# A change to a kernel

A Trainium2 kernel in Tile. Each change is traced through the code before it is run; then its result is given, and at the end why.

## The inputs

From the reference program:

~~~python
D_MODEL = 1024
BATCH = 1
SEQ = 256
DEPTH = 2
HEAD_DIM = 64
ROT_DIM = HEAD_DIM // 4
ROPE_THETA = 500000.0
BLOCK_Q = 128
NORM_EPS = 1e-6
N_EVEN = (DEPTH + 1) // 2
N_ODD = DEPTH // 2
A_HEADS = 8
A_KV_HEADS = 2
IDX_HEADS = 8
IDX_DIM = 32
IDX_ROT = IDX_DIM // 4
TOPK_MAX = 256
B_HEADS = 8
DILATED_PATTERNS = ((128, 1), (512, 4), (2048, 16))
EVEN_SPLITS = (A_HEADS * HEAD_DIM, A_KV_HEADS * HEAD_DIM, A_KV_HEADS * HEAD_DIM,
               IDX_HEADS * IDX_DIM, IDX_DIM, IDX_HEADS,
               B_HEADS * HEAD_DIM, B_HEADS * HEAD_DIM, B_HEADS * HEAD_DIM)
EVEN_IN = sum(EVEN_SPLITS)
EVEN_MIX = (A_HEADS + B_HEADS) * HEAD_DIM
C_HEADS = 8
C_NOPE = 64
C_ROPE = 32
C_V = 64
Q_LORA = 256
KV_LORA = 128
D_RNN = 512
RG_BLOCKS = 8
RG_BW = D_RNN // RG_BLOCKS
CONV_W = 4
RG_C = 8.0
ODD_SPLITS = (Q_LORA, KV_LORA, C_ROPE, D_RNN, D_RNN)
ODD_IN = sum(ODD_SPLITS)
ODD_MIX = C_HEADS * C_V + D_RNN
D_FF = 3584
N_EXPERTS = 8
TOP_K = 2
D_FF_EXPERT = 3584
~~~

The reference program's inputs, by name, type and shape:

~~~text
x: float32 [1, 256, 1024]
ev_norm_mix: float32 [1, 1024]
ev_w_in: float32 [1, 1024, 2600]
ev_w_out: float32 [1, 1024, 1024]
ev_norm_ffn: float32 [1, 1024]
ffn_w_gate: float32 [1, 1024, 3584]
ffn_w_up: float32 [1, 1024, 3584]
ffn_w_down: float32 [1, 3584, 1024]
od_norm_mix: float32 [1, 1024]
od_w_in: float32 [1, 1024, 1440]
mla_q_norm: float32 [1, 256]
mla_w_uq: float32 [1, 256, 768]
mla_kv_norm: float32 [1, 128]
mla_w_ukv: float32 [1, 128, 1024]
rg_conv_w: float32 [1, 4, 512]
rg_conv_b: float32 [1, 512]
rg_w_a: float32 [1, 8, 64, 64]
rg_b_a: float32 [1, 512]
rg_w_x: float32 [1, 8, 64, 64]
rg_b_x: float32 [1, 512]
rg_lambda: float32 [1, 512]
od_w_out: float32 [1, 1024, 1024]
od_norm_ffn: float32 [1, 1024]
moe_router: float32 [1, 1024, 8]
moe_w_gate: float32 [1, 8, 1024, 3584]
moe_w_up: float32 [1, 8, 1024, 3584]
moe_w_down: float32 [1, 8, 3584, 1024]
final_norm: float32 [1024]
~~~

## The kernel

This version passes the check below. Parts that the changes do not touch are left out, as marked.

~~~python
from contextlib import ExitStack
import numpy as np
import concourse.bass as bass
import concourse.tile as tile
from concourse import mybir
F32 = mybir.dt.float32
F32R = mybir.dt.float32r
BF16 = mybir.dt.bfloat16
I32 = mybir.dt.int32
AF = mybir.ActivationFunctionType
ALU = mybir.AluOpType
AXX = mybir.AxisListType.X
PSUM = bass.MemoryType.PSUM
P = 128
S = 256
NT = 2
D = 1024
KD = 8
# ... lines 19 to 27 left out
DEBUG = {}
# ... lines 29 to 39 left out
CE_W = _o
# ... lines 41 to 46 left out
SV = {}
# ... lines 48 to 50 left out
    SV[_n] = (_o, _o + _w)
    _o += _w
SV_W = _o
def trunk(tc, I, out):
    nc = tc.nc
    ctx = ExitStack()
    with ctx:
        glob = ctx.enter_context(tc.tile_pool(name="glob", bufs=1))
        tiny = ctx.enter_context(tc.tile_pool(name="tiny", bufs=2))
        rawp = ctx.enter_context(tc.tile_pool(name="rawp", bufs=6))
        wp = ctx.enter_context(tc.tile_pool(name="wp", bufs=4))
# ... lines 62 to 69 stand in the diff
        nc.scalar.dma_start(sv, I["sv"])
        cb = glob.tile([P, CB_W], BF16, name="cb")
        nc.scalar.dma_start(cb, I["cb"])
        def c_f(n):
            return cf[:, CF[n][0]:CF[n][1]]
        def c_b(n):
            return cb[:, CB[n][0]:CB[n][1]]
# ... lines 77 to 82 stand in the diff
        def pstile(w=512):
            return ps.tile([P, 512], F32, name="pst", tag="pst")[:, :w]
        def load(src, w):
            t = rawp.tile([P, 4096], F32, name="raw", tag="raw")
            nc.sync.dma_start(t[:, :w], src)
            return t
        def carve(*shapes):
            t = rawp.tile([P, 4096], F32, name="raw", tag="raw")
            o, r = 0, []
            for sh in shapes:
                n = int(np.prod(sh))
                a = t[:, o:o + n]
                o += n
                names = "abcd"[:len(sh)]
                if len(sh) > 1:
                    a = a.rearrange(f"p ({' '.join(names)}) -> p {' '.join(names)}",
                                    **{names[i]: sh[i] for i in range(1, len(sh))})
                r.append(a)
            return r
        def split(src, w):
            h = wp.tile([P, 1024], F32R, name="wH", tag="wH")
            l = wp.tile([P, 1024], F32R, name="wL", tag="wL")
# ... lines 105 to 107 left out
        class Direct:
            def chunk(self, src, widths):
                self.raw, self.at = load(src, sum(widths)), 0
# ... lines 111 to 113 left out
        class Stream:
            def __init__(self):
                self.plan, self.ready, self.made = [], [], 0
            def chunk(self, src, widths):
                o = 0
                for w in widths:
                    self.plan.append((src if o == 0 else None, sum(widths), o, w))
                    o += w
            def next(self, w):
                while len(self.ready) <= AHEAD and self.made < len(self.plan):
                    src, total, o, n = self.plan[self.made]
# ... lines 125 to 131 left out
        ws = Stream()
        for n, w in (("w_idx", 592), ("w_qa", 1024), ("w_kva", 1024), ("w_qb", 1024), ("w_kb", 1024), ("w_vb", 1024)):
            ws.chunk(I[n], [w] * (2 if n == "w_kva" else 4))
        for n in range(2):
            ws.chunk(I["w_eo"][n], [1024] * 4)
        for c in range(NC + 1):
            if c < NC:
                ws.chunk(I["f_gu"][2 * c], [1024] * 4)
                ws.chunk(I["f_gu"][2 * c + 1], [1024] * 4)
            if c > 0:
# ... lines 142 to 149 stand in the diff
            if j < NE * NC:
                ws.chunk(I["m_g"][j // NC, j % NC], [1024] * 4)
                ws.chunk(I["m_u"][j // NC, j % NC], [1024] * 4)
            if j > 0:
                ws.chunk(I["m_d"][(j - 1) // NC, (j - 1) % NC], [1024] * 4)
        def mm3(group, w):
            for o, a, b, st, sp in group:
                nc.tensor.matmul(o, a[0], b[0], start=st, stop=False)
                nc.tensor.matmul(o, a[w], b[1 - w], start=False, stop=False)
            for o, a, b, st, sp in group:
                nc.tensor.matmul(o, a[1 - w], b[w], start=False, stop=sp)
        def rsqrt_mean(ss, n, width):
            q = tiny.tile([P, n], F32, name="rq", tag=f"rq{n}")
            nc.vector.tensor_scalar(q, ss, 1.0 / width, EPS, op0=ALU.mult, op1=ALU.add)
            i1 = tiny.tile([P, n], I32, name="ri", tag=f"ri{n}")
            nc.vector.tensor_scalar(i1, q.bitcast(I32), 1, None, op0=ALU.logical_shift_right)
            y = tiny.tile([P, n], F32, name="ry", tag=f"ry{n}")
            nc.vector.tensor_scalar(y.bitcast(I32), i1, -1.0, float(0x5F3759DF), op0=ALU.mult, op1=ALU.add)
            qh = tiny.tile([P, n], F32, name="rh", tag=f"rh{n}")
            nc.vector.tensor_scalar(qh, q, -0.5, None, op0=ALU.mult)
            t = tiny.tile([P, n], F32, name="rt", tag=f"rt{n}")
            for _ in range(3):
                for j in range(n):
                    c = slice(j, j + 1)
                    nc.vector.scalar_tensor_tensor(t[:, c], y[:, c], qh[:, c], y[:, c], op0=ALU.mult, op1=ALU.mult)
                for j in range(n):
                    c = slice(j, j + 1)
                    nc.vector.scalar_tensor_tensor(y[:, c], t[:, c], 1.5, y[:, c], op0=ALU.add, op1=ALU.mult)
# ... lines 178 to 186 stand in the diff
                        nc.tensor.transpose(pt[:, k, tt * P:(tt + 1) * P], src(k0 + k, tt), idn)
                if gain is None:
                    nc.scalar.activation(H[:, k0:k0 + n, :], pt[:, :n, :], AF.Copy)
                    nc.vector.tensor_tensor(L[:, k0:k0 + n, :], pt[:, :n, :],
                                            H[:, k0:k0 + n, :].bitcast(F32), op=ALU.subtract)
                else:
                    for k in range(n):
                        g = gain[:, k0 + k:k0 + k + 1]
                        nc.scalar.activation(H[:, k0 + k, :], pt[:, k, :], AF.Copy, scale=g)
# ... lines 196 to 211 stand in the diff
            for tt in range(NT):
                dg = pool.tile([P, P], F32, name="dg", tag="dg", bufs=2)
                nc.vector.tensor_scalar(dg, idn, r[:, tt:tt + 1], None, op0=ALU.mult)
# ... lines 215 to 221 stand in the diff
                wH, wL = ws.next(kp * n)
                group = []
                for k in range(k0, k0 + kp):
                    m = slice((k - k0) * n, (k - k0 + 1) * n)
                    for tt in range(NT):
                        c = slice(tt * P, (tt + 1) * P)
# ... lines 228 to 245 stand in the diff
            ss = ss.rearrange("p (t w) -> p t w", t=NT)
            for tt in range(NT):
                a = pool.tile([P, nh, w], F32, name="rpa", tag="rpa", bufs=1)
                b = pool.tile([P, nh, w], F32, name="rpb", tag="rpb", bufs=1)
                x = t[:, tt, :, off:off + w]
                cB = cc[:, tt, None, :].to_broadcast([P, nh, w])
                s1 = ss[:, tt, None, 0:half].to_broadcast([P, nh, half])
                s2 = ss[:, tt, None, half:w].to_broadcast([P, nh, half])
                nc.vector.tensor_tensor(a, x, cB, op=ALU.mult)
                nc.vector.tensor_tensor(b[:, :, 0:half], x[:, :, half:w], s1, op=ALU.mult)
                nc.vector.tensor_tensor(b[:, :, half:w], x[:, :, 0:half], s2, op=ALU.mult)
                nc.vector.tensor_tensor(x, a, b, op=ALU.add)
        def attention(b, qT, kT, masks, va, cnt, o, pool, pairs=False):
# ... lines 259 to 287 left out
            nc.vector.reciprocal(rc, ov[:, :, 64])
            for a in range(2 if pairs else 1):
                n = 2 if pairs else 4
                h = slice(a * n, (a + 1) * n)
                nc.vector.tensor_tensor(o[:, a] if pairs else o, ov[:, h, 0:64],
                                        rc[:, h, None].to_broadcast([P, n, 64]), op=ALU.mult)
        def transposes(dst, blocks, rows=P):
            for i in range(0, len(blocks), 4):
                n = min(4, len(blocks) - i)
                tp = pstile()
# ... lines 298 to 317 stand in the diff
                def f(tt, p):
                    nc.scalar.activation(t[:, tt, :], p, AF.Copy, scale=scale[:, tt:tt + 1])
                return f
            proj_tok(296, hH, hL, copy_to(idx, rm))
            rope(idx[:, :, 0:288].rearrange("p t (h d) -> p t h d", d=32), 9, 32, 0, 4,
                 c_e("ccI"), c_e("ssI"), ew)
            ki4 = ev.tile([P, NT, 4, 32], F32, name="ki4")
            nc.vector.tensor_copy(ki4, idx[:, :, None, 256:288].to_broadcast([P, NT, 4, 32]))
            wi = tiny.tile([P, NT, 8], F32, name="wi", tag="wi")
            nc.vector.tensor_scalar(wi, idx[:, :, 288:296], 8.0 ** -0.5, None, op0=ALU.mult)
# ... lines 328 to 332 left out
            for b in range(NT):
                w = (b + 1) * P
                acc = ew.tile([P, S], F32, name="acc", tag="acc")
                cbias = c_e("cb")[:, S - w:S]
# ... lines 337 to 358 left out
                nc.vector.tensor_tensor(mb, mm, cbias, op=ALU.add)
                mA.append(mb)
            def ev_kv(tt, p):
                r = rm[:, tt:tt + 1]
                nc.scalar.activation(ka[:, tt, :], p[:, 0:128], AF.Copy, scale=r)
                nc.scalar.activation(vaA[:, tt, :, 0:64], p[:, 128:256].rearrange("p (n d) -> p n d", n=2), AF.Copy,
                                     scale=r)
            proj_tok(256, hH, hL, ev_kv)
            rope(qa.rearrange("p t (h d) -> p t h d", d=64), 8, 64, 0, 8, c_e("ccA"), c_e("ssA"), ew)
            rope(ka.rearrange("p t (h d) -> p t h d", d=64), 2, 64, 0, 8, c_e("ccA"), c_e("ssA"), ew)
# ... lines 369 to 375 stand in the diff
                       [qb[:, tt, a * P:(a + 1) * P] for a in range(4) for tt in range(NT)])
            proj_tok(512, hH, hL, copy_to(kb, rm))
            rope(kb.rearrange("p t (h d) -> p t h d", d=64), 8, 64, 0, 8, c_e("ccA"), c_e("ssA"), ew)
            transposes(kbT.rearrange("p a t -> p (a t)"),
                       [kb[:, tt, a * P:(a + 1) * P] for a in range(4) for tt in range(NT)])
            def ev_vb(tt, p):
                nc.scalar.activation(vaB[:, tt, :, 0:64], p.rearrange("p (n d) -> p n d", n=8), AF.Copy,
                                     scale=rm[:, tt:tt + 1])
            proj_tok(512, hH, hL, ev_vb)
            for b in range(NT):
                w = (b + 1) * P
                q = slice(b * P, (b + 1) * P)
                for n in range(2):
                    r = slice(n * 64, (n + 1) * 64)
                    ov = o[:, b, 0:512].rearrange("p (i n d) -> p i n d", n=2, d=64)[:, :, n, :]
                    attention(b, lambda h: qaT[r, h, q], lambda h: kaT[r, :], [(mA[b], 0, w)],
                              lambda h, st: vaA[:, st, n, :], None, ov, ew)
            for b in range(NT):
                q = slice(b * P, (b + 1) * P)
                mk = [(c_b("tri"), 0, P)] if b == 0 else [(c_b("mB"), 0, S)]
                for hg in range(2):
                    def hd(h):
                        return hg * 4 + (0, 2, 1, 3)[h]
                    def pr(h):
                        hh = hd(h)
                        return slice((hh % 2) * 64, (hh % 2) * 64 + 64), hh // 2
# ... lines 402 to 417 stand in the diff
                y.append(pb.tile([P, 2, 512], F32, name=f"y{tt}", tag="pbt"))
            def ff_down(c, aH, aL):
                for f in range(4):
                    wH, wL = ws.next(1024)
                    group = []
                    for tt in range(NT):
                        t = slice(tt * P, (tt + 1) * P)
                        for n in range(2):
                            m = slice(n * 512, (n + 1) * 512)
                            group.append((y[tt][:, n, :], (aH[:, f, t], aL[:, f, t]), (wH[:, m], wL[:, m]),
# ... lines 428 to 430 left out
            for c in range(NC):
                aH = fw.tile([P, 4, S], F32R, name="aH", tag="aH")
                aL = fw.tile([P, 4, S], F32R, name="aL", tag="aL")
                for f in range(4):
                    gu = pstile().rearrange("p (a t) -> p a t", a=2)
                    for j in range(2):
                        prod_ch(gu[:, j, :], hH, hL)
                    sg = fw.tile([P, S], F32, name="sg", tag="sg")
                    su = fw.tile([P, S], F32, name="su", tag="su")
                    nc.vector.tensor_tensor(sg, gu[:, 0, :], rb, op=ALU.mult)
                    nc.scalar.activation(sg, sg, AF.Silu)
                    nc.vector.tensor_tensor(su, gu[:, 1, :], rb, op=ALU.mult)
                    nc.vector.tensor_tensor(sg, sg, su, op=ALU.mult)
                    nc.scalar.activation(aH[:, f, :], sg, AF.Copy)
                    nc.vector.tensor_tensor(aL[:, f, :], sg, aH[:, f, :].bitcast(F32), op=ALU.subtract)
                if pend is not None:
# ... lines 447 to 470 stand in the diff
                    for f2 in range(2):
                        prod_ch(pt[:, f2, :], hH, hL)
                    evac(hf, pt)
            def ev_xr(hf, p):
                nc.vector.tensor_tensor(xr[:, hf * 2:hf * 2 + 2, 3:], p, rb[:, None, :].to_broadcast([P, 2, S]),
                                        op=ALU.mult)
# ... lines 477 to 485 stand in the diff
            nc.vector.tensor_scalar(ss2[:, :, 1:2], ss2[:, :, 1:2], 2.0, None, op0=ALU.mult)
            r2 = rsqrt_mean(ss2.rearrange("p t a -> p (t a)"), 4, 256)
            for tt in range(NT):
                nc.vector.tensor_scalar(cn[:, tt, 0:256], cq[:, tt, 0:256], r2[:, 2 * tt:2 * tt + 1], None, op0=ALU.mult)
# ... lines 490 to 499 stand in the diff
                uH, uL = ws.next(768)
                for tt in range(NT):
                    pt = pstile(384)
                    t = slice(tt * P, (tt + 1) * P)
                    mm3([(pt, (cH[:, k, t], cL[:, k, t]),
                          (uH[:, k * 384:(k + 1) * 384], uL[:, k * 384:(k + 1) * 384]), k == 0, k == 1)
                         for k in range(2)], 1)
                    nc.scalar.activation(qf[:, tt, hg * 4:hg * 4 + 4, :], pt.rearrange("p (h d) -> p h d", d=96),
                                         AF.Copy, scale=96.0 ** -0.5)
            uH, uL = ws.next(1024)
            for hg in range(2):
                for tt in range(NT):
                    pt = pstile()
                    t = slice(tt * P, (tt + 1) * P)
                    m = slice(hg * 512, (hg + 1) * 512)
                    mm3([(pt, (cH[:, 2, t], cL[:, 2, t]), (uH[:, m], uL[:, m]), True, True)], 1)
                    p4 = pt.rearrange("p (h d) -> p h d", d=128)
                    nc.scalar.activation(kf[:, tt, hg * 4:hg * 4 + 4, 0:64], p4[:, :, 0:64], AF.Copy)
                    nc.vector.tensor_copy(vC[:, tt, hg * 4:hg * 4 + 4, 0:64], p4[:, :, 64:128])
            rope(qf, 8, 96, 64, 16, c_f("ccM"), c_f("ssM"), ow)
# ... lines 520 to 564 stand in the diff
                    pt = pstile().rearrange("p (a t) -> p a t", a=2)
                    for a in range(2):
                        j = j2 * 2 + a
# ... lines 568 to 575 stand in the diff
            nc.vector.tensor_scalar(den, th, 1.0, None, op0=ALU.add)
            nc.vector.reciprocal(den, den)
            nc.vector.scalar_tensor_tensor(den.rearrange("p a t -> p (a t)"), th.rearrange("p a t -> p (a t)"), 0.5,
                                           den.rearrange("p a t -> p (a t)"), op0=ALU.mult, op1=ALU.mult)
            nc.scalar.activation(den, den, AF.Sqrt)
# ... lines 581 to 595 stand in the diff
                    ov = o[:, b, hg * 256:(hg + 1) * 256].rearrange("p (i d) -> p i d", d=64)
# ... lines 597 to 606 stand in the diff
            hnH = mo.tile([P, NT, D], F32R, name="hnH")
# ... lines 608 to 627 stand in the diff
                for k in range(KD):
                    nc.tensor.matmul(pt, hnT[:, k, tt * P:(tt + 1) * P], rt[:, k, :], start=k == 0, stop=k == KD - 1)
                nc.vector.tensor_scalar(lg[:, tt, 0:8], pt, rm[:, tt:tt + 1], None, op0=ALU.mult)
            for tt in range(NT):
                nc.vector.scalar_tensor_tensor(hn, xs[:, tt, :], rm[:, tt:tt + 1], gb, op0=ALU.mult, op1=ALU.mult)
                nc.scalar.activation(hnH[:, tt, :], hn, AF.Copy)
                nc.vector.tensor_tensor(hnL[:, tt, :], hn, hnH[:, tt, :].bitcast(F32), op=ALU.subtract)
            top = mo.tile([P, NT, 8], F32, name="top")
            wk = mo.tile([P, NT, 16], F32, name="wk")
            sel = mo.tile([P, NT, NE], F32, name="sel")
# ... lines 638 to 678 left out
            def gather(Se, n=2):
# ... lines 680 to 689 left out
                ST = mw.tile([P, 2, NT, P], F32R, name="ST", tag="ST")
# ... lines 691 to 696 left out
            def ffn_in(ws, xH, xL, between=None):
                gu = []
                for i in range(2):
# ... lines 700 to 702 left out
                    for k0 in range(0, KD, 2):
                        wH, wL = ws.next(1024)
# ... lines 705 to 712 left out
            def flip(h):
                tp = pstile().rearrange("p (f j) -> p f j", f=4)
                for f in range(4):
                    nc.tensor.transpose(tp[:, f, :], h[:, f * P:(f + 1) * P], idn)
                aH = mw.tile([P, 4, P], F32R, name="aH", tag="aH", bufs=1)
                aL = mw.tile([P, 4, P], F32R, name="aL", tag="aL", bufs=1)
                nc.scalar.activation(aH, tp, AF.Copy)
                nc.vector.tensor_tensor(aL, tp, aH.bitcast(F32), op=ALU.subtract)
                return aH, aL
            def ffn_out(ws, aH, aL, y, first, last):
                for f in range(4):
                    wH, wL = ws.next(1024)
                    mm3([(y[:, n, :], (aH[:, f, :], aL[:, f, :]),
# ... lines 726 to 733 stand in the diff
                return yH, yL
            def combine(yH, yL, gcol, ST):
                for tt in range(NT):
                    for n in range(2):
                        pt = pstile()
                        nc.tensor.matmul(pt, ST[:, tt, :], yH[:, n, :], start=True, stop=False)
                        nc.tensor.matmul(pt, ST[:, tt, :], yL[:, n, :], start=False, stop=True)
                        d = xs[:, tt, n * 512:(n + 1) * 512]
                        nc.vector.scalar_tensor_tensor(d, pt, gcol[:, tt, :], d, op0=ALU.mult, op1=ALU.add)
            cur = gather(onehot(posp[:, :, 0:2]))
            steps = [(e, c) for e in range(NE) for c in range(NC)]
            done = None
            prev = None
            for e, c in steps + [(NE, 0)]:
# ... lines 748 to 759 left out
                done = None
                if prev is not None:
                    _, pe_, pc, py, pST = prev
                    ffn_out(ws, *act["a"], py, pc == 0, pc == NC - 1)
                    if pc == NC - 1:
                        done = (*y_split(py), gate[:, :, pe_:pe_ + 1], pST)
# ... lines 766 to 769 left out
                if e + 1 < NE and e % 2 == 1:
                    if c == NC - 3:
                        Sn = onehot(posp[:, :, e + 1:e + 3])
# ... lines 773 to 781 stand in the diff
            cnt = nc.values_load(mci[0:1, 0:1], min_val=0, max_val=S)
            with tc.If(cnt > CAP):
                with tc.tile_pool(name="dr", bufs=1, space=bass.MemoryType.DRAM) as dr:
# ... lines 785 to 787 left out
                    with tc.For_i(0, NE, 1) as e:
                        re = mw.tile([P, NT, 2], F32, name="re", tag="re")
                        nc.sync.dma_start(re, rd[bass.ds(e, 1)].rearrange("a p t g -> (a p) t g"))
                        def w(n, c):
                            return I[n][bass.ds(e, 1), c].rearrange("a p n -> (a p) n")
                        (xH, xL, ST), = gather(onehot(re[:, :, 0:1], 1), 1)
                        y = pb.tile([P, 2, 512], F32, name="y", tag="pbt")
                        for c in range(NC):
                            dw = Direct()
                            def take():
                                dw.chunk(w("m_u", c), [1024] * 4)
                            dw.chunk(w("m_g", c), [1024] * 4)
                            h = ffn_in(dw, xH, xL, take)
# ... lines 801 to 814 stand in the diff
    inv = (1.0 / (np.float32(500000.0) ** (np.arange(half, dtype=np.float32) * np.float32(2.0 / rot)))).astype(np.float32)
    ang = (np.arange(S, dtype=np.float32)[:, None] * inv[None, :]).astype(np.float32)
    c, s = np.cos(ang.astype(np.float64)), np.sin(ang.astype(np.float64))
    cc = np.concatenate([c, c], 1).astype(np.float32).reshape(NT, P, rot).transpose(1, 0, 2).reshape(P, -1)
    ss = np.concatenate([-s, s], 1).astype(np.float32).reshape(NT, P, rot).transpose(1, 0, 2).reshape(P, -1)
    return cc, ss
def _consts():
    import ml_dtypes
    cf = np.zeros((P, CF_W), np.float32)
    ce = np.zeros((P, CE_W), np.float32)
# ... lines 825 to 834 left out
    for n, rot in (("A", 16), ("I", 8), ("M", 32)):
        cc, ss = _rope_table(rot)
# ... lines 837 to 848 left out
    return cf, ce, cb.astype(ml_dtypes.bfloat16)
def _layout(inp):
    g = {k: np.asarray(v) for k, v in inp.items()}
    def kt(w):
        k, n = w.shape
        return np.ascontiguousarray(w.reshape(k // P, P, n).transpose(1, 0, 2).reshape(P, -1))
    def ch(w):
        n = w.shape[1]
        return np.ascontiguousarray(
            w.reshape(KD, P, n // 512, 4, P).transpose(2, 1, 3, 0, 4).reshape(n // 512, P, 4096))
# ... lines 859 to 865 stand in the diff
    perm = [0, 4, 1, 5, 2, 6, 3, 7]
    A["w_idx"] = kt(np.concatenate([qi, ki, wi], 1))
    A["w_qa"] = kt(qa.reshape(D, 8, 64)[:, perm].reshape(D, 512))
    A["w_kva"] = kt(np.concatenate([ka, va], 1))
    A["w_qb"], A["w_kb"], A["w_vb"] = kt(qb), kt(kb), kt(vb)
    wo = g["ev_w_out"][0]
    wo = np.concatenate([wo[:512].reshape(8, 64, D)[perm].reshape(512, D), wo[512:]], 0)
    A["w_eo"] = np.stack([kt(wo[:, :512]), kt(wo[:, 512:])])
    gu = np.stack([ch(g["ffn_w_gate"][0]), ch(g["ffn_w_up"][0])], 1).reshape(NC, 2, P, 2, 2, 1024)
    A["f_gu"] = np.ascontiguousarray(gu.transpose(0, 3, 2, 4, 1, 5).reshape(2 * NC, P, 4096))
# ... lines 876 to 882 left out
    bd = np.zeros((P, 2, 4, P), np.float32)
# ... lines 884 to 891 left out
    sv = np.zeros((P, SV_W), np.float32)
# ... lines 893 to 904 left out
        A[n] = np.ascontiguousarray(
            g[k][0].reshape(NE, KD, P, NC, 512).transpose(0, 3, 2, 1, 4).reshape(NE, NC, P, 4096))
# ... lines 907 to 909 left out
def kernel(**inputs):
    import concourse.bacc as bacc
    from concourse.bass_utils import run_bass_kernel_spmd
    A = _layout(inputs)
    nc = bacc.Bacc("TRN2", target_bir_lowering=False, num_devices=1)
    I = {}
    arrays = {}
    for n, a in A.items():
        arrays["in_" + n] = np.ascontiguousarray(a)
        I[n] = nc.dram_tensor("in_" + n, a.shape, mybir.dt.from_np(a.dtype), kind="ExternalInput").ap()
# ... lines 920 to 924 left out
~~~

## The check

Each version is built for the chip and then run in the instruction-level simulator with its race detector on. The run must end, and the outputs must be finite and agree with the reference within bounds. A version can fail by a data race, a semaphore race, a deadlock, NaN or inf, wrong values, a read of memory that it has not written, or a refusal by the build. The simulator fills memory that was never written with NaN and refuses most reads of bytes that still belong to an earlier tile. Tile gives a tile its slot at its first write; tiles of one tag take their slots in the order in which the code first writes them, while other ready work may be reordered; a deadlock over slots is found when the kernel is built. The race detector takes semaphore waits and drains, with what follows from them, as order. Queue order serves between TensorE's matmuls and transposes, except in the row-tile case below; on another engine it does not order a compute instruction's write after an earlier compute instruction's read, whatever the distance. It also counts as data races, when nothing orders them, two engines on one PSUM bank and 32-partition quadrant, reads included; two matmuls from different row tiles of one tiling mode into one bank and quadrant; and two Pool instructions in which different Q7 cores both read or both write the same 16 partitions, the cores being counted from each operand's start partition. A wait on an engine's compute instruction covers its earlier compute instructions. Most reads of SBUF or PSUM bytes last written under another tensor's name are refused, padding included.

## Change 1, to the kernel above

~~~diff
--- before.py
+++ after.py
@@ -62,8 +62,8 @@
         pb = ctx.enter_context(tc.tile_pool(name="pb", bufs=2, space=PSUM))
         ps = ctx.enter_context(tc.tile_pool(name="ps", bufs=4, space=PSUM))
         xs = glob.tile([P, NT, D], F32, name="xs")
-        for tt in range(NT):
-            nc.sync.dma_start(xs[:, tt, :], I["x"][tt])
+        for n in range(2):
+            nc.sync.dma_start(xs[:, :, n * 512:(n + 1) * 512], I["x"][n])
         cf = glob.tile([P, CF_W], F32, name="cf")
         nc.scalar.dma_start(cf, I["cf"])
         sv = glob.tile([P, SV_W], F32, name="sv")
@@ -77,6 +77,7 @@
         def c_s(n):
             return sv[:, SV[n][0]:SV[n][1]]
         idn = c_f("idn")
+        sq = glob.tile([P, 512], BF16, name="sq")
         ones = glob.tile([P, P], F32, name="ones")
         nc.gpsimd.memset(ones, 1.0)
         idb = c_b("idb")
@@ -142,8 +143,8 @@
                 ws.chunk(I["f_d"][c - 1], [1024] * 4)
         ws.chunk(I["w_c"], [832] * 4)
         ws.chunk(I["w_xr"], [1024] * 4)
+        ws.chunk(I["w_uqkv"], [768, 768, 1024])
         ws.chunk(I["w_gr"], [1024] * 4)
-        ws.chunk(I["w_uqkv"], [768, 768, 1024])
         for n in range(2):
             ws.chunk(I["w_oo"][n], [1024] * 4)
         for j in range(NE * NC + 1):
@@ -178,9 +179,9 @@
             return y
         def sumsq(src, scratch, dst):
             nc.scalar.activation(scratch, src, AF.Square, accum_out=dst)
-        def trans_split(src, nk, gain, H, L):
-            for k0 in range(0, nk, 2):
-                n = min(2, nk - k0)
+        def trans_split(src, ks, gain, H, L):
+            for k0 in range(ks.start, ks.stop, 2):
+                n = min(2, ks.stop - k0)
                 pt = pstile().rearrange("p (k t) -> p k t", k=2)
                 for k in range(n):
                     for tt in range(NT):
@@ -196,16 +197,34 @@
                         nc.vector.scalar_tensor_tensor(L[:, k0 + k, :], pt[:, k, :], g,
                                                        H[:, k0 + k, :].bitcast(F32),
                                                        op0=ALU.mult, op1=ALU.subtract)
-        def rstd(sq):
-            ss = tiny.tile([P, NT], F32, name="ss", tag="ss")
-            for tt in range(NT):
-                sumsq(xs[:, tt, :], sq, ss[:, tt:tt + 1])
-            return rsqrt_mean(ss, NT, D)
-        def norm_T(gain, pool):
-            H = pool.tile([P, KD, S], F32R, name="hTH", tag="hTH")
-            L = pool.tile([P, KD, S], F32R, name="hTL", tag="hTL")
-            trans_split(lambda k, tt: xs[:, tt, k * P:(k + 1) * P], KD, gain, H, L)
-            return H, L, rstd(pool.tile([P, D], F32, name="sq", tag="sq"))
+        class Norm:
+            def __init__(self, gain, pool=None, fp=None):
+                self.gain, self.fp = gain, fp
+                self.ss = tiny.tile([P, 2, NT], F32, name="ss", tag="ss")
+                if fp is None:
+                    self.H = pool.tile([P, KD, S], F32R, name="hTH", tag="hTH")
+                    self.L = pool.tile([P, KD, S], F32R, name="hTL", tag="hTL")
+            def half(self, n):
+                ks = range(4 * n, 4 * n + 4)
+                def src(k, tt):
+                    return xs[:, tt, k * P:(k + 1) * P]
+                if self.fp is None:
+                    trans_split(src, ks, self.gain, self.H, self.L)
+                else:
+                    for k in range(ks.start, ks.stop, 2):
+                        pt = pstile().rearrange("p (k t) -> p k t", k=2)
+                        for i in range(2):
+                            for tt in range(NT):
+                                nc.tensor.transpose(pt[:, i, tt * P:(tt + 1) * P], src(k + i, tt), idn)
+                        for i in range(2):
+                            nc.scalar.activation(self.fp[:, k + i, :], pt[:, i, :], AF.Copy,
+                                                 scale=self.gain[:, k + i:k + i + 1])
+                for tt in range(NT):
+                    sumsq(xs[:, tt, n * 512:(n + 1) * 512], sq, self.ss[:, n, tt:tt + 1])
+            def rstd(self):
+                t = tiny.tile([P, NT], F32, name="sst", tag="sst")
+                nc.vector.tensor_tensor(t, self.ss[:, 0, :], self.ss[:, 1, :], op=ALU.add)
+                return rsqrt_mean(t, NT, D)
         def spread(r, pool):
             rb = pool.tile([P, S], F32, name="rb", tag="rb")
             pt = pstile(S)
@@ -215,7 +234,7 @@
                 nc.tensor.matmul(pt[:, tt * P:(tt + 1) * P], ones, dg, start=True, stop=True)
             nc.scalar.activation(rb, pt, AF.Copy)
             return rb
-        def proj_tok(n, H, L, evac):
+        def proj_tok(n, H, L, evac, hook=None):
             pts = [pstile(), pstile()]
             kp = 4 if n <= 256 else 2
             for k0 in range(0, KD, kp):
@@ -228,18 +247,21 @@
                         group.append((pts[tt][:, :n], (H[:, k, c], L[:, k, c]), (wH[:, m], wL[:, m]),
                                       k == 0, k == KD - 1))
                 mm3(group, 1)
+                if hook is not None and k0 + kp == KD // 2:
+                    hook()
             for tt in range(NT):
                 evac(tt, pts[tt][:, :n])
         def prod_ch(o, H, L):
             wH, wL = ws.next(1024)
             mm3([(o, (wH[:, k * P:(k + 1) * P], wL[:, k * P:(k + 1) * P]), (H[:, k, :], L[:, k, :]),
                   k == 0, k == KD - 1) for k in range(KD)], 0)
-        def out_proj(H, L):
+        def out_proj(H, L, norm):
             for n in range(2):
                 def ev(tt, p, n=n):
                     d = xs[:, tt, n * 512:(n + 1) * 512]
                     nc.vector.tensor_tensor(d, d, p, op=ALU.add)
-                proj_tok(512, H, L, ev)
+                proj_tok(512, H, L, ev, (lambda: norm.half(0)) if n == 1 else None)
+            norm.half(1)
         def rope(t, nh, hd, off, half, cc, ss, pool):
             w = 2 * half
             cc = cc.rearrange("p (t w) -> p t w", t=NT)
@@ -298,20 +320,23 @@
                 for j in range(n):
                     nc.tensor.transpose(tp[:rows, j * P:(j + 1) * P], blocks[i + j], idn)
                 nc.scalar.activation(dst[:, i * P:(i + n) * P], tp[:rows, :n * P], AF.Copy)
+        hs_ = ExitStack()
+        hp = hs_.enter_context(tc.tile_pool(name="hp", bufs=1, reuse_waits="tile"))
         with ExitStack() as ph:
             ev = ph.enter_context(tc.tile_pool(name="ev", bufs=1, reuse_waits="tile"))
             ew = ph.enter_context(tc.tile_pool(name="ew", bufs=2, reuse_waits="tile"))
-            ce = ev.tile([P, CE_W], F32, name="ce")
+            idx, qa, ka, qb, kb = carve((NT, 296), (NT, 512), (NT, 128), (NT, 512), (NT, 512))
+            qaT, qbT, kbT, kaT, qiT, kiT = carve((4, S), (4, S), (4, S), (S,), (2, S), (S,))
+            o, vaB, vaA, ce = carve((NT, D), (NT, 8, 65), (NT, 2, 65), (CE_W,))
             nc.scalar.dma_start(ce, I["ce"])
             def c_e(n):
                 return ce[:, CE[n][0]:CE[n][1]]
-            idx, qa, ka, qb, kb = carve((NT, 296), (NT, 512), (NT, 128), (NT, 512), (NT, 512))
-            qaT, qbT, kbT, kaT, qiT, kiT = carve((4, S), (4, S), (4, S), (S,), (2, S), (S,))
-            hH, hL, rm = norm_T(c_s("g_em"), ev)
+            norm = Norm(c_s("g_em"), hp)
+            norm.half(0)
+            norm.half(1)
+            hH, hL, rm = norm.H, norm.L, norm.rstd()
             rm8 = tiny.tile([P, NT], F32, name="rm8", tag="rm8")
             nc.vector.tensor_scalar(rm8, rm, 0.125, None, op0=ALU.mult)
-            vaA = ev.tile([P, NT, 2, 65], F32, name="vaA")
-            vaB = ev.tile([P, NT, 8, 65], F32, name="vaB")
             nc.gpsimd.memset(vaA[:, :, :, 64:65], 1.0)
             nc.gpsimd.memset(vaB[:, :, :, 64:65], 1.0)
             def copy_to(t, scale):
@@ -369,7 +394,6 @@
             transposes(qaT.rearrange("p a t -> p (a t)"),
                        [qa[:, tt, a * P:(a + 1) * P] for a in range(4) for tt in range(NT)])
             transposes(kaT, [ka[:, tt, :] for tt in range(NT)])
-            o = ev.tile([P, NT, D], F32, name="o")
             proj_tok(512, hH, hL, copy_to(qb, rm8))
             rope(qb.rearrange("p t (h d) -> p t h d", d=64), 8, 64, 0, 8, c_e("ccA"), c_e("ssA"), ew)
             transposes(qbT.rearrange("p a t -> p (a t)"),
@@ -402,16 +426,44 @@
                     ov = o[:, b, 512 + hg * 256:512 + (hg + 1) * 256].rearrange("p (i n d) -> p n i d", n=2, d=64)
                     attention(b, lambda h: qbT[pr(h)[0], pr(h)[1], q], lambda h: kbT[pr(h)[0], pr(h)[1], :],
                               mk, lambda h, st: vaB[:, st, hd(h), :], c_e("cnt"), ov, ew, pairs=True)
-            oH = ev.tile([P, KD, S], F32R, name="oH", tag="hTH")
-            oL = ev.tile([P, KD, S], F32R, name="oL", tag="hTL")
-            trans_split(lambda k, tt: o[:, tt, k * P:(k + 1) * P], KD, None, oH, oL)
-            out_proj(oH, oL)
+            lam = c_s("lam")
+            nl = glob.tile([P, 4], F32, name="nl")
+            nc.vector.tensor_scalar(nl, lam, -1.0, None, op0=ALU.mult)
+            ab = glob.tile([P, 4], F32, name="ab")
+            nc.vector.tensor_tensor(ab, lam, nl, op=ALU.min)
+            ex = glob.tile([P, 4], F32, name="ex")
+            nc.scalar.activation(ex, ab, AF.Exp)
+            s_ = glob.tile([P, 4], F32, name="lm_s")
+            nc.vector.tensor_scalar(s_, ex, 2.0, None, op0=ALU.add)
+            nc.vector.reciprocal(s_, s_)
+            nc.vector.tensor_tensor(s_, s_, ex, op=ALU.mult)
+            s2 = glob.tile([P, 4], F32, name="lm_s2")
+            nc.vector.tensor_tensor(s2, s_, s_, op=ALU.mult)
+            pl = glob.tile([P, 4], F32, name="pl")
+            nc.vector.memset(pl, 1.0 / 17.0)
+            for d in (15, 13, 11, 9, 7, 5, 3, 1):
+                nc.vector.tensor_tensor(pl, pl, s2, op=ALU.mult)
+                nc.vector.tensor_scalar(pl, pl, 1.0 / d, None, op0=ALU.add)
+            nc.vector.tensor_tensor(pl, pl, s_, op=ALU.mult)
+            nc.vector.tensor_scalar(nl, nl, 0.0, None, op0=ALU.max)
+            nc.vector.scalar_tensor_tensor(pl, pl, 2.0, nl, op0=ALU.mult, op1=ALU.add)
+            sp4 = glob.tile([P, 4], F32, name="sp4")
+            sm4 = glob.tile([P, 4], F32, name="sm4")
+            nc.vector.tensor_scalar(sp4, pl, 4.0, None, op0=ALU.mult)
+            nc.vector.tensor_scalar(sm4, pl, -4.0, None, op0=ALU.mult)
+            hb = glob.tile([P, 8], F32, name="hb")
+            nc.vector.tensor_scalar(hb, sv[:, SV["ba"][0]:SV["bx"][1]], 0.5, None, op0=ALU.mult)
+            oH = ev.tile([P, KD, S], F32R, name="oH")
+            oL = ev.tile([P, KD, S], F32R, name="oL")
+            trans_split(lambda k, tt: o[:, tt, k * P:(k + 1) * P], range(KD), None, oH, oL)
+            norm = Norm(c_s("g_ef"), hp)
+            out_proj(oH, oL, norm)
             if "ev" in DEBUG:
                 nc.sync.dma_start(DEBUG["ev"].rearrange("t p d -> p t d"), xs)
         with ExitStack() as ph:
             ff = ph.enter_context(tc.tile_pool(name="ff", bufs=1, reuse_waits="tile"))
             fw = ph.enter_context(tc.tile_pool(name="fw", bufs=2, reuse_waits="tile"))
-            hH, hL, rm = norm_T(c_s("g_ef"), ff)
+            hH, hL, rm = norm.H, norm.L, norm.rstd()
             rb = spread(rm, ff)
             y = []
             for tt in range(NT):
@@ -447,24 +499,27 @@
                     ff_down(*pend)
                 pend = (c, aH, aL)
             ff_down(*pend)
-            for tt in range(NT):
-                nc.vector.tensor_tensor(xs[:, tt, :], xs[:, tt, :], y[tt].rearrange("p a n -> p (a n)"), op=ALU.add)
+            norm = Norm(c_s("g_om"), hp)
+            for n in range(2):
+                for tt in range(NT):
+                    d = xs[:, tt, n * 512:(n + 1) * 512]
+                    nc.vector.tensor_tensor(d, d, y[tt][:, n, :], op=ALU.add)
+                norm.half(n)
             if "ff" in DEBUG:
                 nc.sync.dma_start(DEBUG["ff"].rearrange("t p d -> p t d"), xs)
         with ExitStack() as ph:
             od = ph.enter_context(tc.tile_pool(name="od", bufs=1, reuse_waits="tile"))
             ow = ph.enter_context(tc.tile_pool(name="ow", bufs=2, reuse_waits="tile"))
-            bd = od.tile([P, 2, 4, P], F32, name="bd")
-            nc.gpsimd.dma_start(bd, I["bd"])
             cq, qf, kf = carve((NT, 416), (NT, 8, 96), (NT, 8, 96))
             qT, kT = carve((8, S), (8, S))
-            hH, hL, rm = norm_T(c_s("g_om"), od)
+            hH, hL, rm = norm.H, norm.L, norm.rstd()
+            rb = spread(rm, od)
             def copy_cq(tt, p):
                 nc.scalar.activation(cq[:, tt, :], p, AF.Copy, scale=rm[:, tt:tt + 1])
             proj_tok(416, hH, hL, copy_cq)
-            xr = od.tile([P, 4, 3 + S], F32, name="xr", tag="xr")
+            gr, xr, cn, bd = carve((4, S), (4, 3 + S), (NT, 384), (2, 4, P))
+            nc.gpsimd.dma_start(bd, I["bd"])
             nc.gpsimd.memset(xr[:, :, 0:3], 0.0)
-            gr = od.tile([P, 4, S], F32, name="gr")
             def proj_ch(evac):
                 for hf in range(2):
                     pt = pstile().rearrange("p (a t) -> p a t", a=2)
@@ -477,9 +532,7 @@
             def ev_gr(hf, p):
                 d = gr[:, hf * 2:hf * 2 + 2, :]
                 nc.vector.tensor_tensor(d, p, rb[:, None, :].to_broadcast([P, 2, S]), op=ALU.mult)
-                nc.scalar.activation(d, d, AF.Gelu_apprx_tanh)
             ss2 = tiny.tile([P, NT, 2], F32, name="ss2", tag="ss2")
-            cn = od.tile([P, NT, 512], F32, name="cn", tag="cn")
             for tt in range(NT):
                 sumsq(cq[:, tt, 0:256], cn[:, tt, 0:256], ss2[:, tt, 0:1])
                 sumsq(cq[:, tt, 256:384], cn[:, tt, 256:384], ss2[:, tt, 1:2])
@@ -490,10 +543,17 @@
                 nc.vector.tensor_scalar(cn[:, tt, 256:384], cq[:, tt, 256:384], r2[:, 2 * tt + 1:2 * tt + 2], None, op0=ALU.mult)
             cHL = od.tile([P, 6, S], F32R, name="cHL", tag="cHL")
             cH, cL = cHL[:, 0:3, :], cHL[:, 3:6, :]
-            rb = spread(rm, od)
             proj_ch(ev_xr)
-            proj_ch(ev_gr)
-            trans_split(lambda k, tt: cn[:, tt, k * P:(k + 1) * P], 3, sv[:, SV["g_q"][0]:SV["g_kv"][1]], cH, cL)
+            xc, ti, th, av = carve((4, S), (4, S), (4, S), (4, S))
+            for j in range(4):
+                def cw(i):
+                    return sv[:, SV["cw"][0] + i * 4 + j:SV["cw"][0] + i * 4 + j + 1]
+                nc.vector.tensor_scalar(xc[:, j, :], xr[:, j, 0:S], cw(0), c_s("cbias")[:, j:j + 1],
+                                        op0=ALU.mult, op1=ALU.add)
+                for i in range(1, 4):
+                    nc.vector.scalar_tensor_tensor(xc[:, j, :], xr[:, j, i:i + S], cw(i), xc[:, j, :],
+                                                   op0=ALU.mult, op1=ALU.add)
+            trans_split(lambda k, tt: cn[:, tt, k * P:(k + 1) * P], range(3), sv[:, SV["g_q"][0]:SV["g_kv"][1]], cH, cL)
             vC = od.tile([P, NT, 8, 65], F32, name="vC")
             nc.gpsimd.memset(vC[:, :, :, 64:65], 1.0)
             for hg in range(2):
@@ -520,45 +580,6 @@
             rope(cq[:, :, None, 384:416], 1, 32, 0, 16, c_f("ccM"), c_f("ssM"), ow)
             for tt in range(NT):
                 nc.vector.tensor_copy(kf[:, tt, :, 64:96], cq[:, tt, None, 384:416].to_broadcast([P, 8, 32]))
-            for t_, s_ in ((qT, qf), (kT, kf)):
-                transposes(t_[0:96].rearrange("p a t -> p (a t)"),
-                           [s_[:, tt, h, :] for h in range(8) for tt in range(NT)], rows=96)
-            xc, ti, th, av = carve((4, S), (4, S), (4, S), (4, S))
-            for j in range(4):
-                def cw(i):
-                    return sv[:, SV["cw"][0] + i * 4 + j:SV["cw"][0] + i * 4 + j + 1]
-                nc.vector.tensor_scalar(xc[:, j, :], xr[:, j, 0:S], cw(0), c_s("cbias")[:, j:j + 1],
-                                        op0=ALU.mult, op1=ALU.add)
-                for i in range(1, 4):
-                    nc.vector.scalar_tensor_tensor(xc[:, j, :], xr[:, j, i:i + S], cw(i), xc[:, j, :],
-                                                   op0=ALU.mult, op1=ALU.add)
-            lam = c_s("lam")
-            nl = od.tile([P, 4], F32, name="nl")
-            nc.vector.tensor_scalar(nl, lam, -1.0, None, op0=ALU.mult)
-            ab = od.tile([P, 4], F32, name="ab")
-            nc.vector.tensor_tensor(ab, lam, nl, op=ALU.min)
-            ex = od.tile([P, 4], F32, name="ex")
-            nc.scalar.activation(ex, ab, AF.Exp)
-            s_ = od.tile([P, 4], F32, name="s_")
-            nc.vector.tensor_scalar(s_, ex, 2.0, None, op0=ALU.add)
-            nc.vector.reciprocal(s_, s_)
-            nc.vector.tensor_tensor(s_, s_, ex, op=ALU.mult)
-            s2 = od.tile([P, 4], F32, name="s2")
-            nc.vector.tensor_tensor(s2, s_, s_, op=ALU.mult)
-            pl = od.tile([P, 4], F32, name="pl")
-            nc.vector.memset(pl, 1.0 / 17.0)
-            for d in (15, 13, 11, 9, 7, 5, 3, 1):
-                nc.vector.tensor_tensor(pl, pl, s2, op=ALU.mult)
-                nc.vector.tensor_scalar(pl, pl, 1.0 / d, None, op0=ALU.add)
-            nc.vector.tensor_tensor(pl, pl, s_, op=ALU.mult)
-            nc.vector.tensor_scalar(nl, nl, 0.0, None, op0=ALU.max)
-            nc.vector.scalar_tensor_tensor(pl, pl, 2.0, nl, op0=ALU.mult, op1=ALU.add)
-            sp4 = od.tile([P, 4], F32, name="sp4")
-            sm4 = od.tile([P, 4], F32, name="sm4")
-            nc.vector.tensor_scalar(sp4, pl, 4.0, None, op0=ALU.mult)
-            nc.vector.tensor_scalar(sm4, pl, -4.0, None, op0=ALU.mult)
-            hb = od.tile([P, 8], F32, name="hb")
-            nc.vector.tensor_scalar(hb, sv[:, SV["ba"][0]:SV["bx"][1]], 0.5, None, op0=ALU.mult)
             tr = od.tile([P, 4, S], F32, name="tr", tag="cHL")
             for g, dst in ((0, tr), (1, ti)):
                 for j2 in range(2):
@@ -568,8 +589,13 @@
                         nc.tensor.matmul(pt[:, a, :], bd[:, g, j, :], xc[:, j, :], start=True, stop=True)
                         nc.scalar.activation(dst[:, j, :], pt[:, a, :], AF.Tanh, scale=0.5,
                                              bias=hb[:, g * 4 + j:g * 4 + j + 1])
+            for t_, s_ in ((qT, qf), (kT, kf)):
+                transposes(t_[0:96].rearrange("p a t -> p (a t)"),
+                           [s_[:, tt, h, :] for h in range(8) for tt in range(NT)], rows=96)
+            proj_ch(ev_gr)
             for j in range(4):
                 nc.scalar.activation(th[:, j, :], tr[:, j, :], AF.Tanh, scale=sp4[:, j:j + 1], bias=sp4[:, j:j + 1])
+            nc.scalar.activation(gr, gr, AF.Gelu_apprx_tanh)
             for j in range(4):
                 nc.scalar.activation(av[:, j, :], tr[:, j, :], AF.Exp, scale=sm4[:, j:j + 1], bias=sm4[:, j:j + 1])
             den = od.tile([P, 4, S], F32, name="den", tag="cHL")
@@ -581,15 +607,15 @@
             nc.vector.scalar_tensor_tensor(ti.rearrange("p a t -> p (a t)"), ti.rearrange("p a t -> p (a t)"), 1.0,
                                            xc.rearrange("p a t -> p (a t)"), op0=ALU.add, op1=ALU.mult)
             nc.vector.tensor_tensor(ti, ti, den, op=ALU.mult)
-            hs = od.tile([P, 4, S], F32, name="hs", tag="xr")
+            hs = xr[:, :, 0:S]
             for j in range(4):
                 nc.vector.tensor_tensor_scan(hs[:, j, :], av[:, j, :], ti[:, j, :], 0.0, op0=ALU.mult, op1=ALU.add)
             nc.vector.tensor_tensor(hs, hs, gr, op=ALU.mult)
-            oH = od.tile([P, KD, S], F32R, name="oH", tag="hTH")
-            oL = od.tile([P, KD, S], F32R, name="oL", tag="hTL")
+            oH = hp.tile([P, KD, S], F32R, name="oH", tag="hTH")
+            oL = hp.tile([P, KD, S], F32R, name="oL", tag="hTL")
             nc.scalar.activation(oH[:, 0:4, :], hs, AF.Copy)
             nc.vector.tensor_tensor(oL[:, 0:4, :], hs, oH[:, 0:4, :].bitcast(F32), op=ALU.subtract)
-            o = od.tile([P, NT, 512], F32, name="o", tag="sq")
+            o = od.tile([P, NT, 512], F32, name="o")
             for b in range(NT):
                 q = slice(b * P, (b + 1) * P)
                 for hg in range(2):
@@ -597,10 +623,14 @@
                     attention(b, lambda h: qT[0:96, hg * 4 + h, q], lambda h: kT[0:96, hg * 4 + h, :],
                               [(c_b("tri"), b * P, (b + 1) * P)],
                               lambda h, st: vC[:, st, hg * 4 + h, :], None, ov, ow)
-            trans_split(lambda k, tt: o[:, tt, k * P:(k + 1) * P], 4, None, oH[:, 4:8, :], oL[:, 4:8, :])
-            out_proj(oH, oL)
+            trans_split(lambda k, tt: o[:, tt, k * P:(k + 1) * P], range(4), None, oH[:, 4:8, :], oL[:, 4:8, :])
+            hnT, gb, hn = carve((KD, S), (D,), (D,))
+            nc.gpsimd.dma_start(gb, I["g_of"].to_broadcast([P, D]))
+            norm = Norm(c_s("g_of"), fp=hnT)
+            out_proj(oH, oL, norm)
             if "od" in DEBUG:
                 nc.sync.dma_start(DEBUG["od"].rearrange("t p d -> p t d"), xs)
+        hs_.close()
         with ExitStack() as ph:
             mo = ph.enter_context(tc.tile_pool(name="mo", bufs=1, reuse_waits="tile"))
             mw = ph.enter_context(tc.tile_pool(name="mw", bufs=2, reuse_waits="tile"))
@@ -608,20 +638,7 @@
             hnL = mo.tile([P, NT, D], F32R, name="hnL")
             lg = mo.tile([P, NT, 16], F32, name="lg")
             nc.vector.memset(lg, PICKED)
-            hnT, gb, hn = carve((KD, S), (D,), (D,))
-            nc.gpsimd.dma_start(gb, I["g_of"].to_broadcast([P, D]))
-            for k in range(0, KD, 2):
-                pt = pstile().rearrange("p (k t) -> p k t", k=2)
-                for i in range(2):
-                    for tt in range(NT):
-                        nc.tensor.transpose(pt[:, i, tt * P:(tt + 1) * P], xs[:, tt, (k + i) * P:(k + i + 1) * P], idn)
-                for i in range(2):
-                    g = c_s("g_of")[:, k + i:k + i + 1]
-                    if i == 0:
-                        nc.scalar.activation(hnT[:, k + i, :], pt[:, i, :], AF.Copy, scale=g)
-                    else:
-                        nc.vector.tensor_scalar(hnT[:, k + i, :], pt[:, i, :], g, None, op0=ALU.mult)
-            rm = rstd(hn)
+            rm = norm.rstd()
             rt = c_s("rt").rearrange("p (k e) -> p k e", k=KD)
             for tt in range(NT):
                 pt = pstile(8)
@@ -726,8 +743,8 @@
                           (wH[:, n * 512:(n + 1) * 512], wL[:, n * 512:(n + 1) * 512]),
                           first and f == 0, last and f == 3) for n in range(2)], 1)
             def y_split(y):
-                yH = wp.tile([P, 2, 512], F32R, name="yH", tag="wH")
-                yL = wp.tile([P, 2, 512], F32R, name="yL", tag="wL")
+                yy = rawp.tile([P, 4, 1024], F32R, name="yy", tag="raw")
+                yH, yL = (yy[:, i, :].rearrange("p (n c) -> p n c", n=2) for i in range(2))
                 for n in range(2):
                     nc.scalar.activation(yH[:, n, :], y[:, n, :], AF.Copy)
                     nc.vector.tensor_tensor(yL[:, n, :], y[:, n, :], yH[:, n, :].bitcast(F32), op=ALU.subtract)
@@ -773,9 +790,6 @@
                     elif c == NC - 2:
                         cur = gather(Sn)
                 prev = (h, e, c, y, ST)
-            combine(*done)
-            if "mo" in DEBUG:
-                nc.sync.dma_start(DEBUG["mo"].rearrange("t p d -> p t d"), xs)
             route = mo.tile([P, NT, 2, NE], F32, name="route")
             nc.vector.tensor_scalar(route[:, :, 0, :], posp, -float(CAP), None, op0=ALU.add)
             nc.vector.tensor_copy(route[:, :, 1, :], gate)
@@ -801,14 +815,19 @@
                             dw.chunk(w("m_d", c), [1024] * 4)
                             ffn_out(dw, *flip(h), y, c == 0, c == NC - 1)
                         combine(*y_split(y), re[:, :, 1:2], ST)
+            combine(*done)
             of, gf = carve((NT, D), (D,))
             nc.gpsimd.dma_start(gf, I["g_f"].to_broadcast([P, D]))
-            r = rstd(of[:, 1, :])
-            for tt in range(NT):
+            ss = tiny.tile([P, NT, 2], F32, name="ssf", tag="ssf")
+            for tt in range(NT):
+                for n in range(2):
+                    sumsq(xs[:, tt, n * 512:(n + 1) * 512], sq, ss[:, tt, n:n + 1])
+                t = tiny.tile([P, 1], F32, name="st", tag="st")
+                nc.vector.tensor_tensor(t, ss[:, tt, 0:1], ss[:, tt, 1:2], op=ALU.add)
+                r = rsqrt_mean(t, 1, D)
                 for n in range(2):
                     c = slice(n * 512, (n + 1) * 512)
-                    nc.vector.scalar_tensor_tensor(of[:, tt, c], xs[:, tt, c], r[:, tt:tt + 1], gf[:, c],
-                                                   op0=ALU.mult, op1=ALU.mult)
+                    nc.vector.scalar_tensor_tensor(of[:, tt, c], xs[:, tt, c], r, gf[:, c], op0=ALU.mult, op1=ALU.mult)
                     nc.sync.dma_start(out[0, tt * P:(tt + 1) * P, c], of[:, tt, c])
 def _rope_table(rot):
     half = rot // 2
@@ -859,7 +878,7 @@
     def col(v):
         return v.reshape(-1, P).T
     A = {}
-    A["x"] = g["x"].reshape(NT, P, D)
+    A["x"] = g["x"].reshape(NT, P, 2, 512).transpose(2, 1, 0, 3)
     A["cf"], A["ce"], A["cb"] = _consts()
     w = g["ev_w_in"][0]
     qa, ka, va, qi, ki, wi, qb, kb, vb = np.split(w, np.cumsum([512, 128, 128, 256, 32, 8, 512, 512]), axis=1)
~~~

### Trace

1. The hunks, in order.
- a. The x load becomes two column halves of `xs`; the last hunk lays `A["x"]` out as (2, P, NT, 512).
- b. New `sq` [P,512] BF16 in `glob`.
- c. Stream plan: `w_uqkv` before `w_gr`.
- d. `trans_split` takes a range; class `Norm` (tags `ss`, `sst`, `hTH`, `hTL`).
- e. `hook` in `proj_tok`; `out_proj` calls `norm.half`.
- f. New pool `hp` (bufs=1); `o, vaB, vaA, ce` carved from tag `raw` (bufs=6).
- g. The `lam` block moves into `glob`; even `oH/oL` get their own names in `ev`.
- h. The FFN tail adds by halves and calls `norm.half(n)`.
- i. Odd phase: `gr, xr, cn, bd` carved; conv, transposes, `proj_ch(ev_gr)` and Gelu moved; `hs` aliases `xr`; `oH/oL` in `hp`; `hnT, gb, hn` carved early.
- j. `y_split` uses a `raw` tile; `combine(*done)` moves after `tc.If`; the final norm runs per token tile.

2. Hunk a. x as (NT,P,2,512) transposed (2,1,0,3) gives [n][p][tt][512]. That is the shape of `xs[:, :, n*512:(n+1)*512]`, and `np.ascontiguousarray(a)` in `kernel` makes it dense. Shapes agree.

3. Carve sizes against 4096 floats. Even: 2048+1040+260 = 3348, leaving 748 for `CE_W`. Its definition is left out; the printed uses (`ccA`/`ssA` 32 each, `ccI`/`ssI` 16 each, `cb` sliced up to S = 256, `cnt`) add to 352 plus `cnt`. Odd: 1024+1036+768+1024 = 3852. Router: 2048+1024+1024 = 4096 exactly. `cn` shrinks to 384 and its highest index is `cn[:, tt, 256:384]`. All printed slices fit.

4. Stream order. After the change the odd phase consumes `w_c` (832×4), `proj_ch(ev_xr)` (4×1024), `ws.next(768)` twice and `ws.next(1024)`, then `proj_ch(ev_gr)`, then `out_proj`. The plan reads w_c, w_xr, w_uqkv, w_gr, w_oo: the same sequence.

5. The hook. For n=512, `kp` = 2 and k0 runs 0, 2, 4, 6; `k0 + kp == 4` fires at k0=2 of the n=1 call. Columns 0:512 of `xs` were already updated by the n=0 `ev`, so `half(0)` reads final values. `norm.half(1)` follows the n=1 evacuation.
PSUM: `pts` hold two of four `pst` slots from k0=0. The hook's two transpose tiles take the other two, the n=0 tiles having been released by `ev`. Each [P,512] fp32 tile is its own bank, so the transposes clear no written-bits of the open groups.

6. Tags `hTH/hTL`, one slot each. Sequence: Norm g_em, Norm g_ef, Norm g_om, odd `oH/oL`.
- g_ef is first written in the hook; g_em's last reader is `proj_tok(512, hH, hL, ev_vb)`, earlier. `out_proj` reads `ev`'s `oH`, not this tag, so no cycle forms.
- g_om is written after the last `prod_ch` of the FFN.
- Odd `oH[:, 0:4, :]` is written after `proj_ch(ev_gr)`.
- The g_of norm writes `hnT`, so the odd `out_proj` can keep reading `oH`.
Every predecessor's last read precedes the successor's first write in code.

7. `raw` slots, six. Even phase: three carves live, three left for stream chunks. Odd phase: A (`cq,qf,kf`), B (`qT,kT`), C (`gr,xr,cn,bd`), D (`xc,ti,th,av`). B now takes its slot at the transposes, after D. Does the stream starve? At `w_uqkv`, A, C, D are held and three are free. At the transposes A, B, C, D are held and two are free; the `w_gr` chunk releases once split, and A releases after the transposes. At `carve((KD, S), (D,), (D,))` A and D are finished, C is freed after `oL[:, 0:4]`, B after attention. `AHEAD` and the body of `next` are left out; the printed lines show at least two free slots throughout.

8. Moved reads. `hs = xr[:, :, 0:S]` is written by the scan after the conv's last read `xr[:, j, i:i + S]`, under one tile name. `gr` is fully written by `ev_gr` for hf 0 and 1 before the whole-tile Gelu. `tr` shares tag `cHL` and is first written after the last `cH` matmul. `sp4`, `sm4`, `hb` sit in `glob`, written from `sv`. `self.ss[:, n, tt]` is filled for all four entries before `rstd`. `hn` is written by the `scalar_tensor_tensor` before its reads. `sq` is only written, and the sums leave through `accum_out` into fp32. None of these reads precedes its write.

9. Space. Removed from pools: fp32 `sq` 4 KiB, `ce`, `vaA`, `vaB`, `o` 8 KiB from `ev`; `xr`, `gr`, `cn`, `bd` about 16 KiB from `od`. Added: 16 KiB `oH/oL` in `ev`, `sq` 1 KiB, `o` 4 KiB in `od`. Even growth is a few KiB at most; the total cannot be formed from the printed lines.

10. `y_split`. `yy` [P,4,1024] F32R is 16 KiB, the size of a `raw` slot. Only i = 0, 1 are used; both are written for n = 0, 1 before `combine` reads them. ScalarE copy to F32R and VectorE subtract with one PSUM input are legal forms.

11. `combine(*done)` after the `If`. `done = (*y_split(py), gate[...], pST)` of the last expert now stays live across the block: `yy`, `gate` and `pST`. `yy` holds one of six `raw` slots; inside, `dw.chunk` and `y_split` need at most four. `gate` is in no rotating use there.
`pST` comes from `ST = mw.tile([P, 2, NT, P], F32R, name="ST", tag="ST")` in `mw` (bufs=2). Gathers: `cur` for experts 0-1 (tile 0), then at e = 1, 3, 5 tiles 1, 2, 3. Tile 2 (experts 4-5) is last read by expert 5's combine and frees its slot. Tile 3 (experts 6-7) stays live until the moved `combine`. The loop body calls `gather(..., 1)` once and allocates one more `ST`, which takes tile 2's slot on trips e = 0, 4 and 7 alike and is read by the inner `combine`. One live plus one new equals two slots. How the builder treats a tag live across `If` and `For_i` is not printed, and the Trainium skill does not say.
Values: both `combine` calls add into `xs`, so the order changes only rounding. With `cnt <= CAP` the block is skipped and `done` is read as written.

12. Final norm. `ss[:, tt, 0:2]` is written before `t`; `r` is [P,1] fp32, a legal pointer scalar. `rq1`..`ry1` tags have two slots for two trips. `of[:, tt, c]` is written before each store. The removed `rstd(of[:, 1, :])` wrote only scratch.

13. Weighing. No certain fault appeared. Possible ones, in rank: a slot deadlock at build from `pST` and `yy` living across the `If`, or from four carves in `raw`; then SBUF space in the even phase. The riskiest new access is the read of `pST` in the moved `combine(*done)`; it is closed by `mw = ... bufs=2` with a single `gather` in the loop body. The forecast is a pass.

Verdict before the run: it passes the check (chance of passing: 62 in 100).

### Result

The version deadlocked.

~~~text
DeadlockException: Deadlock detected!
Tile raw_13188 (needed by I-13103, BassTileConditionalBlock from kernel.py::797) is waiting for a slot of tag 'raw' (without tag= or offset=, a tile's tag is its name) of pool 'rawp' (bufs=6); only 1 of that tag's slots is held (by yy_13081), but this control-flow block can't start until as many are free as its body uses.
If the tiles on a line above must be live at the same time, raise bufs= for their tag or give some of them another tag.
  line 940, in kernel: with tile.TileContext(nc, schedule_with_timeline_sim=True) as tc:
~~~

## Trying a fix

The message says that the `tc.If` block cannot start: its body needs more free `raw` slots than exist while `yy_13081` holds one of six. `y_split` made that tile for the last expert, and the change moved its reader, `combine(*done)`, behind the block, which in turn waits for the slot. The body loads three chunks per `c`, 21 in all with D_FF_EXPERT / 512 = 7, and then writes `yy`: 22 tiles turning over six slots. Five are free and do not suffice, so it claims all six; step 11's "at most four" was the slip. A repair must end `yy` before the block. Reading it there also ends `pST` in `ST`, the same pattern in `mw`, which more `bufs` for `raw` would leave live across the block.

~~~diff
--- before.py
+++ after.py
@@ -794,4 +794,5 @@
             nc.vector.tensor_scalar(route[:, :, 0, :], posp, -float(CAP), None, op0=ALU.add)
             nc.vector.tensor_copy(route[:, :, 1, :], gate)
+            combine(*done)
             cnt = nc.values_load(mci[0:1, 0:1], min_val=0, max_val=S)
             with tc.If(cnt > CAP):
@@ -816,5 +817,4 @@
                             ffn_out(dw, *flip(h), y, c == 0, c == NC - 1)
                         combine(*y_split(y), re[:, :, 1:2], ST)
-            combine(*done)
             of, gf = carve((NT, D), (D,))
             nc.gpsimd.dma_start(gf, I["g_f"].to_broadcast([P, D]))
~~~

With `combine(*done)` before the block, `yy` and `ST` are released by instructions that do not depend on it, so all six `raw` slots can become free. The routing work still precedes the combine, and no storage is added. The additions into `xs` return to their old order. What remains is a fault that the deadlock hid, in the moved odd phase or the final norm; the trace found none there, so a pass is likely. Chance of passing: 85 in 100.

The patched version passed the check.

The run confirms that the build no longer deadlocks and that the version passes the simulator check; it was not run on a chip. The patch cures the fault: `yy` has its last reader before the block. It gives up the combine's place behind the `If` and keeps the rest of change 1, `yy` in `raw` included. The try called `ST` the same pattern, but the printed body makes one `ST` and one of its two slots was free, so by the rule of the message it need not block; that was not tested. Nor must a repair end `yy` before the block: the message also offers another tag, which was not tried. The run showed no further fault hidden by the deadlock. The count of 22 covers the printed lines; parts of `gather`, `Direct` and `ffn_in` are left out, and tiles made there could only add to it.

## Why change 1 failed

The deciding rule comes from the message: an `If` block starts only when as many slots of a tag are free as its body uses. The block's own `combine` adds into the same `xs`, so the moved one could not run first. Before the change `combine(*done)` stood before the `If`, and that was the protection. The old tags `wH` and `wL` of `y_split` were not a second one: the `y_split` in the block writes the same tags, and so does `split`.

On a chip. The build stops while the instructions are being ordered, so no program exists and nothing reaches a chip.

The trace in hindsight. Step 11 reached the place and closed it wrongly. It assumed that the block takes slots one by one as straight-line code does, so that only peak liveness counts. It then admitted that the treatment of a tag live across `If` was unknown, yet step 13 forecast a pass and named `pST` as the riskiest access, although it ranked a slot deadlock from `pST` and `yy` first among the possible faults.

The printed code showed a `raw` tile written before the `If` and read after it, while the body turns over more tiles of that tag than it has slots. The remark that the block is skipped when `cnt <= CAP` has no bearing on a build-time allocation.

On the other suspicions: the patched version no longer holds `pST` across the `If`, so that case is not run. It keeps the four odd-phase carves and the even-phase pools, and it builds.

To carry over. When a change moves a tile's last reader past a `tc.If`, count the slots of its tag that the block's body needs: as many as the tiles of that tag it uses, up to `bufs`. If these and the slots held across the block by tiles that its body does not use together exceed `bufs`, and the reader that would free such a slot must follow the block, expect a deadlock at build.
